# A change to a kernel

A Trainium2 kernel in raw Bass. Each change is traced through the code before it is run; then its result is given, and at the end why.

## The inputs

From the reference program:

~~~python
D_MODEL = 1024
BATCH = 1
SEQ = 1024
DEPTH = 1
GRID_W = 64
CTX_LEN = 256
H_A = 8
KV_A = 2
G_A = H_A // KV_A
DH_A = 64
WINDOW = 128
BLOCK = 128
BAND = BLOCK + 2 * WINDOW
H_B = 8
NOPE_B = 64
ROPE_B = 32
V_B = 64
Q_RANK = 384
KV_RANK = 256
MLA_SCALE = (NOPE_B + ROPE_B) ** -0.5
W_QA = H_A * DH_A
W_KA = KV_A * DH_A
W_VA = KV_A * DH_A
IN_WIDTHS = (W_QA, W_KA, W_VA, Q_RANK, KV_RANK, ROPE_B)
IN_DIM = sum(IN_WIDTHS)
SPLIT_POINTS = tuple(int(v) for v in np.cumsum(IN_WIDTHS)[:-1])
MIX_DIM = H_A * DH_A + H_B * V_B
N_EXPERTS = 16
CAP_FACTOR = 2
D_FF = 512
ROPE_BASE = 10000.0
EPS = 1e-6
CHUNK = 64
GDN_HEADS = 4
GDN_DK = 128
GDN_DV = 128
GDN_CONV = 4
ATT_HEADS = 8
ATT_DH = 64
ATT_BAND = 9
REL_CLIP = 128
D_FF_2 = 2816
FFN_CONV = 3
KEY_A = GDN_HEADS * GDN_DK
VAL_A = GDN_HEADS * GDN_DV
WIDTH_B = ATT_HEADS * ATT_DH
IN_SIZES = (KEY_A, KEY_A, VAL_A, VAL_A, GDN_HEADS, GDN_HEADS,
            WIDTH_B, WIDTH_B, WIDTH_B, D_MODEL, D_MODEL)
D_IN = sum(IN_SIZES)
def setup_inputs(seed=0):
    out = dict(first_inputs(seed))
    for name, value in second_inputs(seed + 1).items():
        if name != "x":
            out[name + "_2"] = value
    return out
def setup_inputs(seed=0):
    import zlib
    import numpy as np
    out = dict(_drawn_inputs(seed))
    spreads = {}
    factors = {'ctx': 2.696,
     'b_mod': 6.66,
     'norm_attn': 8.0,
     'norm_ffn': 6.896,
     'sink': 8.0,
     'q_norm': 8.0,
     'kv_norm': 8.0,
     'w_q_up': 2.856,
     'norm_mix_w_2': 4.714,
     'gdn_norm_w_2': 7.558,
     'norm_ffn_w_2': 13.36,
     'conv_ffn_b_2': 14.256,
     'norm_final_w_2': 7.48,
     'rel_bias_2': 3.419}
    for name, (base, spread) in spreads.items():
        noise = np.random.default_rng([zlib.crc32(name.encode()), seed]).standard_normal(out[name].shape)
        drawn = base * np.exp(spread * noise) if base else spread * noise
        out[name] = __import__('jax').numpy.asarray(drawn.astype(out[name].dtype))
    for name, factor in factors.items():
        out[name] = (out[name] * factor).astype(out[name].dtype)
    return out
~~~

## The kernel

This version passes the check below. Parts that the changes do not touch are left out, as marked.

~~~python
import numpy as np
import concourse.bass as bass
from concourse import mybir
F32 = mybir.dt.float32
BF16 = mybir.dt.bfloat16
U32 = mybir.dt.uint32
I32 = mybir.dt.int32
ALU = mybir.AluOpType
ACT = mybir.ActivationFunctionType
AX = mybir.AxisListType
P = 128
D = 1024
KD = D // P
SEQ, CTX = 1024, 256
NT, NC = SEQ // P, CTX // P
NK = NT + NC
BANK = 512
EPS = 1e-6
NEG = -1e30
HA, GA_, DA = 8, 4, 64
HB, NOPE, ROPE, VB_ = 8, 64, 32, 64
QKB = NOPE + ROPE
QR, KVR = 384, 256
# ... lines 24 to 26 left out
NE, CAP, FF = 16, 128, 512
KF = FF // P
GH, GDK = 4, 128
CHUNK = 64
HS, DS = 8, 64
LEAD = 512
# ... lines 33 to 36 left out
        self.eng, self.sem, self.n = eng, sem, 0
    def put(self, ins):
        ins.then_inc(self.sem, 1)
        self.n += 1
# ... lines 41 to 48 left out
        self.ps = nc.alloc_psum_tensor("banks", [P, 8 * BANK], F32)
# ... lines 50 to 52 left out
    def sem(self, name):
        self.mine.append(self.nc.alloc_semaphore(name))
        return self.mine[-1]
    def kept_sem(self, name):
        return self.nc.alloc_semaphore(name)
# ... lines 58 to 61 left out
    def area(self, name, at, *shape, dtype=F32, parts=P):
        n = int(np.prod(shape)) * (2 if dtype == BF16 else 4) // 4
        assert at + n <= self.words, (name, at, n, self.words)
        return self.nc.alloc_sbuf_tensor_at(name, [parts, *shape], dtype, offset=self.base + 4 * at)
    def bank(self, b, n=BANK):
        return self.ps[:, BANK * b:BANK * b + n]
# ... lines 68 to 82 left out
        def _(act):
            for i in range(0, len(groups), 2):
                pieces, target, scale, shift = groups[i]
                act.wait_ge(tp, i + 1)
                src = c.ps[0:target.shape[0], BANK * (i % 8):BANK * (i % 8) + P * len(pieces)]
                nc.scalar.activation(target, src, ACT.Identity, scale=1.0 if scale is None else scale,
                                     bias=0.0 if shift is None else shift).then_inc(by_act, 1)
# ... lines 90 to 104 left out
        last = nc.tensor.matmul(out[32 * (q % 4):32 * (q % 4) + 32, :], silu[:, q, :], w[:, q, :], start=q < 4, stop=q >= 4, skip_group_check=True)
# ... lines 106 to 109 left out
    cleared, silu, sums, copied, columns, link, scales = (c.sem(f"mod_{s}") for s in ("cleared", "silu", "sums", "copied", "columns", "link", "scales"))
    squared, rooted, inverted, normed, turned, by_act, by_dve = (
        c.sem(f"rows_{s}") for s in ("squared", "rooted", "inverted", "normed", "turned", "by_act", "by_dve"))
# ... lines 113 to 195 left out
    mm, vec, copied, sq, scaled, sd, rs, link, turn = (c.sem(f"in_{s}") for s in
                                                       ("product", "rotated", "copied", "squares", "scaled", "root", "recip", "banks", "link"))
    squared, rooted, inverted, normed, turned, by_act, by_dve = (
        c.sem(f"late_rows_{s}") for s in ("squared", "rooted", "inverted", "normed", "turned", "by_act", "by_dve"))
# ... lines 200 to 210 left out
    def factors(i):
        t0, n, q = groups[i]
        return (k.scale_a if t0 < NT else k.scale_ac)[:, q:q + 1], k.mod[:, q, t0 // NT:t0 // NT + 1]
# ... lines 214 to 318 left out
            def turned_out(slot):
                i = 2 * slot + 1
                dve.wait_ge(turned, i + 1)
                scale, shift = factors(i)
                nc.vector.tensor_scalar(target(i), bank_of(i), scale, shift, ALU.mult, ALU.add).then_inc(by_dve, 1)
# ... lines 324 to 363 left out
            def turned_out(slot):
                i = 2 * slot
                act.wait_ge(turned, i + 1)
                scale, shift = factors(i)
                nc.scalar.activation(target(i), bank_of(i), ACT.Identity, scale=scale, bias=shift).then_inc(by_act, 1)
# ... lines 369 to 403 left out
    mm, act_done, vec, kr, link = (c.sem(f"up{which}_{s}") for s in ("product", "copied", "rotated", "shared", "link"))
# ... lines 405 to 458 left out
            def _(pool):
                src = k.kr_key[:, :, :].unsqueeze(2).to_broadcast([P, NK, HB, ROPE])
                for t in range(n):
                    nc.gpsimd.tensor_copy(k.b_tok[:, t, :, NOPE:QKB], src[:, t]).then_inc(kr, 1)
                pool.wait_ge(kr, n)
# ... lines 464 to 466 left out
        self.masks, self.sink, self.bias = masks, sink, bias
        self.tiles = len(values[0])
def attend_pairs(c, k, name, pairs, bufs, bias_in=None, before=None):
    nc = c.nc
    scored, apart, negmax, exped, sunk, inverted, evened, turned, out_act, out_dve, mixed, taken, link = (
        c.sem(f"{name}_{s}") for s in ("scored", "apart", "negmax", "exped", "sunk", "inverted", "evened", "turned", "out_act", "out_dve",
                                       "mixed", "taken", "link"))
# ... lines 474 to 488 left out
        at = SET * BANK * (u % 2) + e * second(u) + a
        return c.ps[:, at:at + m]
    def both(u):
        at = SET * BANK * (u % 2)
# ... lines 493 to 506 left out
        at = BANK * (TURN + use_of_piece[g] % 2)
# ... lines 508 to 511 left out
    with nc.Block(no_gpsimd_drain=True) as block:
# ... lines 513 to 577 left out
        def _(dve):
# ... lines 579 to 586 left out
            for s in range(-2, n + 1):
                u = s + 2
                if u < n:
# ... lines 590 to 597 left out
                    else:
# ... lines 599 to 603 left out
                        for e in range(2):
                            step.put(nc.vector.tensor_tensor_reduce(out=pre[:, u % 2, e, 0:m], in0=scores(u, e, 0, m), in1=pair.bias[e],
                                                                    scale=1.0, scalar=NEG, op0=ALU.add, op1=ALU.max,
                                                                    accum_out=st[:, 0, e:e + 1]))
# ... lines 608 to 620 left out
        def _(pool):
            for s, pair in enumerate(pairs):
                m = P * pair.tiles
                pool.wait_ge(inverted, s + 1)
                for e in range(2):
                    nc.gpsimd.tensor_tensor(prob[:, s % 3, e, 0:m], prob[:, s % 3, e, 0:m], col[:, s % 4, 0, e:e + 1].to_broadcast([P, m]),
                                            ALU.mult).then_inc(evened, 1)
        @block.scalar
        def _(act):
            for s in range(-2, n):
# ... lines 631 to 633 left out
                if u < n:
                    pair, st = pairs[u], col[:, u % 4]
                    act.wait_ge(negmax, u + 1)
                    if pair.sink is not None:
                        nc.scalar.activation(st[:, 4, :], st[:, 3, :], ACT.Exp).then_inc(sunk, 1)
                    if u >= 3:
                        act.wait_ge(turned, of_pair[u - 3][-1] + 1)
                    m = P * pair.tiles
# ... lines 642 to 648 stand in the diff
    prob, probT, col = bufs
    n, W, HALF = 2 * len(heads), NK * P, NK // 2
# ... lines 651 to 654 left out
        at = W * (u % 2)
# ... lines 656 to 662 left out
        at = BANK * (TURN + (3 * u + i) % 2)
        return c.ps[:, at:at + P * PART[i][1]]
    def turned_out(eng, u, i):
        if i == 1:
            eng.wait_ge(out_dve, u + 1)
        else:
            eng.wait_ge(out_act, 2 * u + (1 if i == 0 else 2))
    def place(u, i):
# ... lines 671 to 678 stand in the diff
                g = 3 * u + i
                if g >= 2:
                    turned_out(pe, (g - 2) // 3, (g - 2) % 3)
# ... lines 682 to 686 left out
            def mix(p, half):
# ... lines 688 to 694 left out
                for j in range(HALF * half, HALF * half + HALF):
                    for e in range(2):
                        last = nc.tensor.matmul(out[64 * e:64 * e + 64, :], heads[p].values[e][j],
                                                probT[:, p % 2, e, P * j:P * j + P], start=j == 0, stop=j == NK - 1,
                                                skip_group_check=True)
                if half == 1:
                    last.then_inc(mixed, 1)
# ... lines 702 to 749 left out
        def _(act):
            for s in range(-2, n):
# ... lines 752 to 757 left out
                if u < n:
# ... lines 759 to 762 left out
                    nc.scalar.activation(prob[:, u % 3, :], scores(u), ACT.Exp, bias=st[:, 0, u % 2:u % 2 + 1],
                                         accum_out=st[:, 1, u % 2:u % 2 + 1]).then_inc(exped, 1)
# ... lines 765 to 767 left out
def first_attention(c, k, d, upto=99):
    nc = c.nc
    g = lambda t: list(range(t, t + 4))
    F = k.F
# ... lines 772 to 775 left out
    k.junk = k.tmp
    k.w_in_in = [c.sem(f"w_in_in{i}") for i in range(3)]
    k.w_out_in = [c.kept_sem(f"w_out_in{i}") for i in range(2)]
    k.late_in = c.sem("late_constants_in")
    k.tile_in = [c.kept_sem(f"tile_in{t}") for t in range(NK)]
# ... lines 781 to 810 left out
    k.OT = c.area("OT", F + 38832, KD, SEQ)
    bufs = (c.area("prob", F + 30464, 3, 2, 5 * P), c.area("probT", F + 34304, 2, 10 * P), c.area("softmax_columns", F + 36864, 4, 5, 2), None)
# ... lines 813 to 816 left out
    for j in range(4):
        for qt in range(NT):
# ... lines 819 to 834 left out
            pairs.append(Pair([k.qT_a[64 * e:64 * e + 64, j, P * qt:P * qt + P] for e in range(2)], keys,
                              [[k.v_a[:, t, 64 * e:64 * e + 64] for t in tiles] for e in range(2)],
                              k.OT[:, j, P * qt:P * qt + P], masks,
# ... lines 838 to 844 stand in the diff
    transpose_groups(c, "turn_qb", groups, k.ident)
    k.v_b = c.area("v_b", F + 14400, NK, 512)
    project_up(c, k, d, "kv")
    k.kT_b = c.area("kT_b", F + 19520, HB, NK * P, parts=QKB)
    groups = [([k.b_tok[:, t, h, :] for t in ts], k.kT_b[:, h, P * ts[0]:P * ts[0] + P * len(ts)], None, None)
              for ts in ([0, 1, 2, 3], [4, 5, 6, 7], [8, 9]) for h in range(HB)]
    transpose_groups(c, "turn_kb", groups, k.ident)
    bufs = (c.area("prob_b", F + 5440, 3, NK * P), c.area("probT_b", F + 9280, 2, 2, NK * P), c.area("softmax_columns_b", F, 4, 3, 2))
# ... lines 853 to 867 stand in the diff
    x1, xn, h2T, junk, stat = k.x1, k.xn, k.h2T, k.junk, k.stat
# ... lines 869 to 876 stand in the diff
        @block.sync
# ... lines 878 to 897 stand in the diff
            sp.dma_start(wd[1][:, :, :], d["w_down"][1]).then_inc(k.wd_in[1], 16)
            sp.wait_ge(slab_summed, 2)
            sp.wait_ge(y_out, 16 * NT)
            sp.dma_start(wg[2][:, :, :], d["w_gate"][2]).then_inc(k.wg_in[2], 16)
            sp.dma_start(wu[2][:, :, :], d["w_up"][2]).then_inc(k.wg_in[2], 16)
# ... lines 903 to 916 stand in the diff
                if t:
                    pe.wait_ge(h_by_act, t)
                    pe.wait_ge(h_by_dve, t)
                for q in range(KD):
                    last = nc.tensor.transpose(c.ps[:, 4 * BANK + P * q:4 * BANK + P * q + P], xn[:, t % 4, P * q:P * q + P], k.ident[:, :])
                last.then_inc(turned, 1)
            def rate(t):
                pe.wait_ge(h_by_act, t + 1)
                pe.wait_ge(h_by_dve, t + 1)
# ... lines 926 to 929 left out
                for q in range(KD):
                    last = nc.tensor.matmul(rated_rows(t)[32 * (q % 4):32 * (q % 4) + 32, :], k.w_router[:, q, :], h2T[:, t % 2, q, :],
                                            start=q < 4, stop=q >= 4, skip_group_check=True)
                last.then_inc(rated, 1)
            def pick(t):
# ... lines 935 to 962 stand in the diff
                nc.tensor.matmul(c.bank(2 + i), k.ident[:, :], k.gate_f[:, BANK * i:BANK * i + BANK], start=True, stop=False)
                nc.tensor.matmul(c.bank(2 + i), k.pick_all[:, :], k.gate_part[i][:, :], start=False, stop=True).then_inc(gate_made, 1)
            pe.wait_ge(ranked, 1)
            for i, (at, src) in enumerate(((0, vals), (0, idxf), (32, rev[0]), (32, rev[1]))):
# ... lines 967 to 969 left out
        def _(act):
            def turned_out(t):
                act.wait_ge(turned, t + 1)
                if t >= 2:
                    act.wait_ge(rated, t - 1)
                for q in range(4):
                    last = nc.scalar.activation(h2T[:, t % 2, q, :], c.ps[:, 4 * BANK + P * q:4 * BANK + P * q + P], ACT.Identity,
                                                scale=k.scale_f[:, q:q + 1], bias=k.mod[:, 16 + q, 0:1])
                last.then_inc(h_by_act, 1)
            def exponents(b):
                act.wait_ge(shifted, b + 1)
                a = aff[:, :, 32 * b:32 * b + NE]
                nc.scalar.activation(a, a, ACT.Exp).then_inc(exped, 1)
            def routed_out(t):
                act.wait_ge(rated, t + 1)
# ... lines 985 to 1006 stand in the diff
                act.wait_ge(slab_summed, i + 1)
                nc.scalar.activation(k.gate_part[i][:, :], c.bank(i), ACT.Identity).then_inc(slab_out, 1)
            for i in range(2):
                act.wait_ge(gate_made, i + 1)
                nc.scalar.activation(k.gate_f[:, BANK * i:BANK * i + BANK], c.bank(2 + i), ACT.Identity).then_inc(gate_out, 1)
# ... lines 1012 to 1029 stand in the diff
                    dve.wait_ge(rated, t - 1)
                for q in range(4, 8):
                    last = nc.vector.tensor_scalar(h2T[:, t % 2, q, :], c.ps[:, 4 * BANK + P * q:4 * BANK + P * q + P], k.scale_f[:, q:q + 1],
                                                   k.mod[:, 16 + q, 0:1], ALU.mult, ALU.add)
                last.then_inc(h_by_dve, 1)
            def normed_tile(t):
                dve.wait_ge(rooted, t + 1)
                nc.vector.reciprocal(stat[:, 2, t:t + 1], stat[:, 1, t:t + 1]).then_inc(inverted, 1)
                dve.wait_ge(inverted, t + 1)
# ... lines 1039 to 1041 left out
                nc.vector.tensor_scalar(xn[:, t % 4, :], x1[:, t, :], stat[:, 2, t:t + 1], None, ALU.mult).then_inc(normed, 1)
            def soften(b, part):
                a, s = aff[:, :, 32 * b:32 * b + NE], cols[:, :, 4 * b:4 * b + 4]
                wide = lambda x: x.unsqueeze(2).to_broadcast([P, 4, NE])
                if part == 0:
                    dve.wait_ge(logits, 4 * b + 4)
# ... lines 1048 to 1052 left out
                else:
                    dve.wait_ge(exped, b + 1)
                    step(nc.vector.reduce_sum(s[:, 1, :], a, AX.X))
# ... lines 1056 to 1084 stand in the diff
            step(nc.vector.tensor_copy(idxf[0:NE, :], idxs[0:NE, :]))
            dve.sem_inc(ranked, 1)
            dve.wait_ge(listed, 4)
# ... lines 1088 to 1095 left out
def experts(c, k, d):
# ... lines 1097 to 1101 left out
    wg, wu, wd = k.expert_w
    with nc.Block(no_gpsimd_drain=True) as block:
        @block.sync
        def _(sp):
            sp.dma_start(k.norm_rows[:, :], d["norm_final"]).then_inc(k.norm_rows_in, 16)
            for e in range(3, NE):
                sp.wait_ge(s["hidden"], e - 2)
                sp.dma_start(wg[e % 3][:, :, :], d["w_gate"][e]).then_inc(k.wg_in[e % 3], 16)
# ... lines 1110 to 1221 left out
                nc.vector.tensor_tensor(h[:, :], c.bank(3), act_out[:, :], ALU.mult).then_inc(s["gated"], 1)
# ... lines 1223 to 1227 left out
def join_blocks(c, k, d, loads, x, xw, junk, stat, hT, w_z, w_ba, ring, ring_in, ba_rows, z, w_v, T, T3):
    nc = c.nc
    squared, weighed, weighed_sq, rooted, inverted, scaled, passed, rooted2, inverted2, normed, turned, by_act, by_dve = (
        c.sem(f"join_{s}") for s in ("squared", "weighed", "weighed_squared", "rooted", "inverted", "scaled", "passed", "rooted2", "inverted2",
                                     "normed", "turned", "by_act", "by_dve"))
    x_out, mix_in = [c.sem(f"x2_out{i}") for i in range(NT)], c.sem("norm_mix_in")
    rows_summed, ba_made, ba_out, ba_picked = c.sem("z_rows_summed"), c.sem("ba_made"), c.sem("ba_out"), c.sem("ba_picked")
    product, copied, gated, stored = (c.sem(f"z_{s}") for s in ("product", "copied", "weighed", "stored"))
    B11, B12, B21, B22 = (hT[:, 4 * a:4 * a + 4, BANK * b:BANK * b + BANK] for a in range(2) for b in range(2))
    with nc.Block(no_gpsimd_drain=True) as block:
# ... lines 1238 to 1262 left out
            def roots(t):
                act.wait_ge(squared, t + 1)
                nc.scalar.activation(stat[:, 1, t:t + 1], stat[:, 0, t:t + 1], ACT.Sqrt, bias=k.eps[:, 0:1]).then_inc(rooted, 1)
# ... lines 1266 to 1268 left out
            def turned_out(t):
                act.wait_ge(turned, t + 1)
                for q in range(4):
                    last = nc.scalar.activation(hT[:, q, P * t:P * t + P], turned_at(t, q), ACT.Identity, scale=k.norm_mix[:, q:q + 1])
                last.then_inc(by_act, 1)
# ... lines 1274 to 1319 left out
            def turned_out(t):
                dve.wait_ge(turned, t + 1)
                if t == 0:
                    dve.wait_ge(mix_in, 16)
                for q in range(4, KD):
                    last = nc.vector.tensor_scalar(hT[:, q, P * t:P * t + P], turned_at(t, q), k.norm_mix[:, q:q + 1], None, ALU.mult)
                last.then_inc(by_dve, 1)
# ... lines 1327 to 1354 left out
        def _(pe):
            def turn(t):
# ... lines 1357 to 1396 left out
def first_experts(c, k, d):
    nc, F = c.nc, k.F
    k.x1 = c.area("x1", F + 9216, NT, D)
    k.xn = c.area("xn", F + 17408, 4, D)
    k.h2T = c.area("h2T", F + 21504, 2, KD, P)
    at = F + 23552
    k.route = (c.area("aff", at, 4, 32 + NE), c.area("affT", at + 192, BANK, parts=32 + NE), c.area("top_vals", at + 704, CAP, parts=32 + NE),
               c.area("top_idx", at + 832, CAP, dtype=U32, parts=32 + NE), c.area("top_idx_f", at + 960, CAP, parts=32 + NE),
               [c.area(f"turned_back{i}", at + 1088 + 128 * i, CAP, parts=32 + NE) for i in range(2)], c.area("route_cols", at + 1344, 3, NT),
               c.area("pairs", at + 1368, 6, NE))
    k.w_router, k.rated, k.pick16 = c.area("w_router", at + 1464, KD, 32), c.area("rated_rows", at + 1720, 2, P), c.area("pick16", at + 1976, NE)
# ... lines 1408 to 1413 stand in the diff
    k.y_dram = nc.dram_tensor("expert_sums", (SEQ, D), F32).ap()
    k.norm_rows_in = c.kept_sem("norm_rows_in")
    k.wg_in, k.wd_in = [c.sem(f"wg_in{i}") for i in range(3)], [c.sem(f"wd_in{i}") for i in range(3)]
# ... lines 1417 to 1425 left out
    k.w_z, k.w_z_in = c.area("w_z", F + 5680, KD, 512), c.kept_sem("w_z_in")
# ... lines 1427 to 1434 left out
class Filler:
# ... lines 1436 to 1438 left out
        self.product, self.copied = c.sem("side_product"), c.sem("side_copied")
# ... lines 1440 to 1443 left out
        at = max(self.points.values(), default=0)
# ... lines 1445 to 1447 left out
    def multiply(self, pe, key):
        nc = self.c.nc
        while self.n < self.points[key]:
            f, half, q = self.n // 16, self.n // 8 % 2, self.n % 8
# ... lines 1452 to 1462 left out
    def copy_out(self, act, key):
        nc = self.c.nc
        while 8 * (self.out + 1) <= self.points[key]:
            u = self.out
            f, half = u // 2, u % 2
# ... lines 1468 to 1483 left out
def delta_features(c, k, d, hT, w, w_in, qv, kT, v_tile, acc, u, sq, T, T3, S, part, rows, w_v):
    nc = c.nc
    rows_out, picked = c.sem("feat_rows_out"), c.sem("feat_picked")
    made, w_summed, first_out, corner_out, combined, tapped, conv, ready, squared, summed = (
        c.sem(f"feat_{s}") for s in ("product", "w_summed", "first_out", "corner_out", "combined", "tapped", "convolved", "ready", "squared",
                                     "summed"))
    K, N, H = 4, 6, BANK
    B11, B21, B22 = (hT[:, 4 * a:4 * a + 4, H * b:H * b + H] for a, b in ((0, 0), (1, 0), (1, 1)))
    T1, T2, T4 = (T[:, i, :, :] for i in range(3))
    BANK_OF = {1: 0, 6: 1, 7: 2, 2: 0, 5: 3, 3: 4, 4: 5}
    FREED = (None, 1, 2, 4, 5, 6)
    ORDER = (1, 6, 7, 2, 5, 3, 4)
# ... lines 1496 to 1503 left out
        flat, at = qv[:, :, :, :, :].rearrange("p h t r n -> p (h t r n)"), 2 * P * (NT * h + t0) - CHUNK
        last = 2 * P * (NT * h + NT - 1) + CHUNK
# ... lines 1506 to 1512 left out
    def factors(f, m):
        return {1: (block_of(f, 0, 0), B11), 2: (block_of(f, 0, 1), B21), 3: (sum_of(f, 2), B22), 4: (block_of(f, 1, 1), T4),
                5: (sum_of(f, 0), T1), 6: (sum_of(f, 1), T2), 7: (block_of(f, 1, 0), T3[:, :, :])}[m]
# ... lines 1516 to 1518 left out
        at = (2 * f + g) * K + K - 1 - j
# ... lines 1520 to 1522 left out
        def _(sp):
            for f in range(2, N):
                sp.wait_ge(made, 7 * (f - 1))
                sp.dma_start(w[f % 2][:, :, :], d["w_feat"][f]).then_inc(w_in[f % 2], 16)
# ... lines 1527 to 1650 left out
def delta_tokens(c, k, d, hT, w_v, v, qv, kT, v_tile, kd, kbg, vb, rows, fill):
    nc = c.nc
    rows_link = c.sem("first_rows_link")
    linear, exped, logged, gated, sums, exponents, scaled = (c.sem(f"gates_{s}") for s in ("linear", "exp", "log", "gate", "sums", "exponents",
                                                                                          "scaled"))
    copied, turned, used, stored, link = (c.sem(f"tokens_{s}") for s in ("copied", "turned", "used", "stored", "link"))
    product = k.v_made
    G = k.gates
    T = NT * GH
# ... lines 1660 to 1665 left out
        def _(sp):
            for f in range(2):
                fill.load_weights(sp, f)
            for t in range(NT):
                sp.wait_ge(copied, t + 1)
                sp.dma_start(k.v_dram[t], v[:, t, :]).then_inc(stored, 16)
            sp.wait_ge(stored, 16 * NT)
# ... lines 1673 to 1700 left out
        def _(pool):
            step = Chain(pool, rows_link)
            pool.wait_ge(exponents, 1)
            decay_rows(nc, k, step, *rows, 0)
            decay_rows(nc, k, step, *rows, 1)
# ... lines 1706 to 1772 left out
    spread, made, exps, exps_q, paired, at, placed, masked, one, base, t1, t1_out, z, sub, fin, uv_out, wt_out, link = (
        c.sem(f"inv_{s}") for s in ("spread", "made", "decay", "decay_q", "paired", "rows", "placed", "masked", "first", "base", "t1", "t1_out",
                                    "z", "sub", "final", "uv_out", "wt_out", "link"))
# ... lines 1776 to 1778 left out
    def bank(t, b, n=W):
        return c.bank(3 * (t % 2) + b, n)
# ... lines 1781 to 1796 left out
        def _(sp):
            for r in range(2):
                sp.dma_start(k.gates[C * r:C * r + C, G_IN, :], k.gates[C - C * r:2 * C - C * r, G_Q, :]).then_inc(gates_turned, 16)
            for f in range(5):
                fill.load_weights(sp, f + 2)
                fill.store(sp, f)
# ... lines 1803 to 1941 left out
def delta_scan(c, k, qv, kd, PT, UV, S, Sg, Us, o, tq, z, fill, gates_turned):
    nc = c.nc
    wq, us, ku, st, sg, ot, link = (c.sem(f"scan_{s}") for s in ("wq", "u", "ku", "state", "decayed", "out", "link"))
    N = SEQ // CHUNK
# ... lines 1946 to 1948 left out
        def _(sp):
            for t in range(NT):
                for r in range(2):
                    sp.dma_start(z[CHUNK * r:CHUNK * r + CHUNK, t], k.z_dram[t, CHUNK - CHUNK * r:2 * CHUNK - CHUNK * r]).then_inc(k.z_in, 16)
            fill.load_weights(sp, 7)
            fill.store(sp, 5)
# ... lines 1955 to 1975 left out
        def _(act):
            fill.copy_out(act, ("scan", N - 1))
# ... lines 1978 to 2005 left out
def gated_norm(c, k, o, z, tmp, cols, oaT, loads, fill):
    nc = c.nc
    sums, rooted, link, made, turned, out = (c.sem(f"gnorm_{s}") for s in ("sums", "root", "link", "made", "turned", "out"))
    T = NT * GH
# ... lines 2010 to 2012 left out
        def _(sp):
            for i in range(2):
                sp.wait_ge(fill.stored[i], 16 * 3)
            for f in range(6):
                sp.dma_start(fill.qkT[:, f, :], k.qk_dram[f]).then_inc(fill.loaded, 16)
            for dst, src, s in loads:
                sp.dma_start(dst, src).then_inc(s, 16)
# ... lines 2020 to 2057 left out
def mix_branches(c, k, d, hT, aT, bT, big, small, S, T, Ta, Tb, part, pr, sig, w_o, x, slot, xn, norm_row, stat, junk, hT3, ffn_w, WT, copies):
    nc = c.nc
    G, N = 8, 16
    s_in = [c.sem(f"branch_s_in{i}") for i in range(2)]
    made, rows_summed, w_summed, first_out, corner_out, combined, opened, scaled, mixed = (
        c.sem(f"branch_{s}") for s in ("product", "rows_summed", "w_summed", "first_out", "corner_out", "combined", "opened", "scaled", "mixed"))
    w_o_in, row_in = [c.sem(f"w_out_2_in{i}") for i in range(2)], c.sem("norm_row_in")
    w_o_summed, t_summed, made_o, copied_o, added = (c.sem(f"out_{s}") for s in ("w_summed", "t_summed", "product", "copied", "added"))
    squared, rooted, inverted, normed, turned, by_act, by_dve, stored = (
        c.sem(f"x3_{s}") for s in ("squared", "rooted", "inverted", "normed", "turned", "by_act", "by_dve", "stored"))
    H = BANK
    BANK_OF = {1: 0, 6: 1, 7: 2, 2: 0, 5: 3, 3: 4, 4: 5}
    FREED = (None, 1, 2, 4, 5, 6)
    ORDER = (1, 6, 7, 2, 5, 3, 4)
# ... lines 2072 to 2077 left out
    def row_sums(g):
        return [(T if g < G else Ta if g < 12 else Tb)[:, i, :, :] for i in range(3)]
# ... lines 2080 to 2095 left out
    def factors(g, m):
        B11, B12, B21, B22 = blocks(g)
        T1, T2, T4 = row_sums(g)
        return {1: (block_of(g, 0, 0), B11), 2: (block_of(g, 0, 1), B21), 3: (sum_of(g, 2), B22), 4: (block_of(g, 1, 1), T4),
                5: (sum_of(g, 0), T1), 6: (sum_of(g, 1), T2), 7: (block_of(g, 1, 0), B12)}[m]
    def ready(g, m):
        return 7 * g + ORDER.index(m) + 1
    PAIRS, USED = NT // 2, 10
# ... lines 2104 to 2263 left out
            def turned_out(n):
                t = TILES[n]
                act.wait_ge(turned, n + 1)
                nc.scalar.activation(hT3[:, 0:4, P * t:P * t + P], c.bank(4).rearrange("p (q n) -> p q n", q=4), ACT.Identity).then_inc(by_act, 1)
# ... lines 2268 to 2320 left out
            def add(g, f):
                at = 2 * (g - 12) + f
                dve.wait_ge(scaled, 2 * (g - G) + f + 1)
                nc.vector.tensor_tensor(sig[:, at, :], sig[:, at, :], sig[:, 8 + at, :], ALU.add).then_inc(mixed, 1)
# ... lines 2325 to 2335 left out
            def turned_out(n):
                t = TILES[n]
                dve.wait_ge(turned, n + 1)
                nc.vector.tensor_copy(hT3[:, 4:8, P * t:P * t + P], c.bank(5).rearrange("p (q n) -> p q n", q=4)).then_inc(by_dve, 1)
# ... lines 2340 to 2421 left out
def ffn_up(c, k, d, hT, raw, L1, L2, X2, act, acc, u, corners, T, part, chain, down):
    nc = c.nc
    NP, H, Q, ENDING, SUMMED, RING = NF2 // 2, BANK, BANK // 2, 4, 6, 8
# ... lines 2425 to 2445 left out
    def added(p, m, n):
        return COMBINED * p + ADDED_AT[m] + n
# ... lines 2448 to 2937 left out
    def put(name, *shape, dtype=F32):
        n = int(np.prod(shape)) * (2 if dtype == BF16 else 4) // 4
        t = c.area("s_" + name, at[0], *shape, dtype=dtype)
        at[0] += -(-n // 8) * 8
        return t
# ... lines 2943 to 3009 left out
        def _(pe):
            pe.wait_ge(fill.loaded, 16 * 6)
            pe.wait_ge(h_in[0], 16 * NT)
# ... lines 3013 to 3113 left out
    def put(name, *shape, dtype=F32, parts=P):
        n = int(np.prod(shape)) * (2 if dtype == BF16 else 4) // 4
        t = c.area(name, at[0], *shape, dtype=dtype, parts=parts)
        at[0] += -(-n // 8) * 8
        return t
# ... lines 3119 to 3226 left out
~~~

## The check

Each version is built for the chip and then run in the instruction-level simulator with its race detector on. The run must end, and the outputs must be finite and agree with the reference within bounds. A version can fail by a data race, a semaphore race, a deadlock, NaN or inf, wrong values, a read of memory that it has not written, or a refusal by the build. The simulator fills memory that was never written with NaN and refuses most reads of bytes that still belong to an earlier tile.

## Change 1, to the kernel above

~~~diff
--- before.py
+++ after.py
@@ -642,7 +642,7 @@
                     for e in range(2):
                         nc.scalar.activation(prob[:, u % 3, e, 0:m], scores(u, e, 0, m) if pre is None else pre[:, u % 2, e, 0:m],
                                              ACT.Exp, bias=st[:, 1, e:e + 1], accum_out=st[:, 2, e:e + 1]).then_inc(exped, 1)
-def attend_latent(c, k, name, heads, bufs, before=None):
+def attend_latent(c, k, name, heads, bufs, d):
     nc = c.nc
     scored, negmax, exped, evened, turned, out_act, out_dve, mixed, taken, link = (
         c.sem(f"{name}_{s}") for s in ("scored", "negmax", "exped", "evened", "turned", "out_act", "out_dve", "mixed", "taken", "link"))
@@ -671,8 +671,19 @@
         a, m = PART[i]
         return probT[:, (u // 2) % 2, u % 2, P * a:P * (a + m)]
     with nc.Block(no_gpsimd_drain=True) as block:
-        if before is not None:
-            block.sync(before)
+        @block.sync
+        def _(sp):
+            sp.dma_start(k.w_out[0], d["w_out"][0]).then_inc(k.w_out_in[0], 16)
+            sp.wait_ge(mixed, n // 4)
+            sp.dma_start(k.w_out[1], d["w_out"][1]).then_inc(k.w_out_in[1], 16)
+        @block.gpsimd
+        def _(pool):
+            for half in range(2):
+                pool.wait_ge(k.w_out_in[half], 16)
+                row = k.gate_a[:, BANK * half:BANK * half + BANK].unsqueeze(1).to_broadcast([P, 2, BANK])
+                for q in range(0, KD, 2):
+                    w = k.w_out[half][:, q:q + 2, :]
+                    nc.gpsimd.tensor_tensor(w, w, row, ALU.mult).then_inc(k.w_out_gated, 1)
         @block.tensor
         def _(pe):
             def turn(u, i):
@@ -838,7 +849,8 @@
                               k.sink[:, :].rearrange("p (e j) -> p j e", e=2)[:, j, :]))
     attend_pairs(c, k, "window", pairs, bufs, before=up_weights)
     k.b_tok = c.area("b_tok", F + 6720, NK, HB, QKB)
-    k.qT_b = c.area("qT_b", F + 30464, HB, SEQ, parts=QKB)
+    qT_and_w = c.area("qT_b_and_w_out", F + 30464, HB, SEQ)
+    k.qT_b = qT_and_w[0:QKB, :, :]
     project_up(c, k, d, "q")
     groups = [([k.b_tok[:, t, h, :] for t in g(t0)], k.qT_b[:, h, P * t0:P * t0 + BANK], QKB ** -0.5, None)
               for t0 in (0, 4) for h in range(HB)]
@@ -853,15 +865,15 @@
     heads = [Pair([k.qT_b[:, 2 * i + e, P * qt:P * qt + P] for e in range(2)], [k.kT_b[:, 2 * i + e, :] for e in range(2)],
                   [[k.v_b[:, t, 64 * (2 * i + e):64 * (2 * i + e) + 64] for t in range(NK)] for e in range(2)],
                   k.OT[:, 4 + i, P * qt:P * qt + P]) for i in range(HB // 2) for qt in range(NT)]
-    k.w_out = [c.area("w_out0", F + 1024, KD, BANK), c.area("w_out1", F + 5120, KD, BANK)]
-    def out_weights(sp):
-        sp.dma_start(k.w_out[0][:, :, :], d["w_out"][0]).then_inc(k.w_out_in[0], 16)
-    attend_latent(c, k, "latent", heads, bufs, before=out_weights)
+    k.w_out = [c.area("w_out0", F + 1024, KD, BANK)[:, :, :],
+               qT_and_w[:, 0:HB // 2, :].rearrange("p h n -> p (h n)").rearrange("p (q n) -> p q n", n=BANK)]
+    k.w_out_gated = c.kept_sem("w_out_gated")
+    attend_latent(c, k, "latent", heads, bufs, d)
 def mix_and_route(c, k, d):
     nc = c.nc
-    product, gated, summed, squared, rooted, inverted, normed, turned, h_by_act, h_by_dve, logits = (
-        c.sem(f"mix_{s}") for s in ("product", "gated", "summed", "squared", "rooted", "inverted", "normed", "turned", "h_by_act", "h_by_dve",
-                                    "logits"))
+    product, first_out, combined, w_summed, rows_summed, squared, rooted, inverted, normed, turned, h_by_act, h_by_dve, logits = (
+        c.sem(f"mix_{s}") for s in ("product", "first_out", "combined", "w_summed", "rows_summed", "squared", "rooted", "inverted", "normed",
+                                    "turned", "h_by_act", "h_by_dve", "logits"))
     shifted, exped, soft, lists, ranked, listed, link = (
         c.sem(f"route_{s}") for s in ("shifted", "exped", "soft", "lists", "ranked", "listed", "link"))
     xn_out, y_out, router_in = [c.sem(f"xn_out{i}") for i in range(4)], c.sem("x1_out"), c.sem("router_in")
@@ -869,8 +881,27 @@
     aff, affT, vals, idxs, idxf, rev, cols, sel = k.route
     wg, wu, wd = k.expert_w
     rated, rows_out = c.sem("route_rated"), c.sem("route_rows_out")
-    slab_in, slab_summed, slab_out, gate_made, gate_out = (c.sem(f"gate_f_{s}") for s in ("slab_in", "summed", "copied", "made", "out"))
+    slab_in = [c.sem(f"gate_f_slab_in{i}") for i in range(2)]
+    slab_summed, slab_out, gate_made, gate_out = (c.sem(f"gate_f_{s}") for s in ("summed", "copied", "made", "out"))
     NR = CAP // 8
+    NPAIR, ORDER, COMBINED = NT // 2, (1, 2, 6, 5, 3, 7, 4), 10
+    BANK_OF = {1: 0, 2: 0, 6: 1, 5: 2, 3: 3, 7: 1, 4: 3}
+    B11, B12, B21, B22 = (k.w_out[half][:, 4 * low:4 * low + 4, :] for low in range(2) for half in range(2))
+    T1, T2, T4 = k.mix_T12[:, 0], k.mix_T12[:, 1], k.mix_T4[:, :, :]
+    def rows_of(t, low):
+        return k.OT[:, 4 * low:4 * low + 4, P * t:P * t + P]
+    def row_sums(p, i):
+        return k.mix_S[:, p % 2, i]
+    def factors(p, m):
+        a, b = 2 * p, 2 * p + 1
+        return {1: (rows_of(a, 0), B11), 2: (rows_of(a, 1), B21), 3: (row_sums(p, 2), B22), 4: (rows_of(b, 1), T4),
+                5: (row_sums(p, 0), T1), 6: (row_sums(p, 1), T2), 7: (rows_of(b, 0), B12)}[m]
+    def made(p, m):
+        return 7 * p + ORDER.index(m) + 1
+    def added(p, n):
+        return COMBINED * p + n
+    def complete(t):
+        return added(t // 2, 5 if t % 2 == 0 else 10)
     def rated_rows(t):
         return c.bank(7 - t // 4)[:, BANK // 2 + P * (t % 2):BANK // 2 + P * (t % 2) + P]
     with nc.Block(no_gpsimd_drain=True) as block:
@@ -878,20 +909,23 @@
         def _(sp):
             for t in range(NT):
                 sp.dma_start(x1[:, t, :], d["x"][0, P * t:P * t + P, :]).then_inc(k.tile_in[t], 16)
-            sp.dma_start(k.w_out[1][:, :, :], d["w_out"][1]).then_inc(k.w_out_in[1], 16)
             sp.dma_start(k.w_router[:, :, :], d["w_router"]).then_inc(router_in, 16)
             sp.dma_start(k.pick16[:, :], d["pick16"]).then_inc(router_in, 16)
-            sp.dma_start(wg[0][:, :, :], d["w_gate"][0]).then_inc(k.wg_in[0], 16)
-            sp.dma_start(wu[0][:, :, :], d["w_up"][0]).then_inc(k.wg_in[0], 16)
-            sp.dma_start(wd[0][:, :, :], d["w_down"][0]).then_inc(k.wd_in[0], 16)
-            sp.wait_ge(product, NT)
-            sp.dma_start(k.gate_slab[0][:, :, :], d["w_mod"][10]).then_inc(slab_in, 16)
-            for t in range(NT):
+            def rows_out_of(t):
                 sp.wait_ge(normed, t + 1)
                 sp.dma_start(k.xn_dram[P * t:P * t + P, :], xn[:, t % 4, :]).then_inc(xn_out[t % 4], 16)
                 sp.dma_start(k.y_dram[P * t:P * t + P, :], x1[:, t, :]).then_inc(y_out, 16)
-            sp.wait_ge(product, 2 * NT)
-            sp.dma_start(k.gate_slab[1][:, :, :], d["w_mod"][11]).then_inc(slab_in, 16)
+            for t in range(NT - 2):
+                rows_out_of(t)
+            sp.wait_ge(product, 7 * NPAIR)
+            for i in range(2):
+                sp.dma_start(k.gate_slab[i][:, :, :], d["w_mod"][10 + i]).then_inc(slab_in[i], 16)
+            sp.wait_ge(combined, COMBINED * NPAIR)
+            sp.dma_start(wg[0][:, :, :], d["w_gate"][0]).then_inc(k.wg_in[0], 16)
+            for t in range(NT - 2, NT):
+                rows_out_of(t)
+            sp.dma_start(wu[0][:, :, :], d["w_up"][0]).then_inc(k.wg_in[0], 16)
+            sp.dma_start(wd[0][:, :, :], d["w_down"][0]).then_inc(k.wd_in[0], 16)
             sp.dma_start(wg[1][:, :, :], d["w_gate"][1]).then_inc(k.wg_in[1], 16)
             sp.dma_start(wu[1][:, :, :], d["w_up"][1]).then_inc(k.wg_in[1], 16)
             sp.wait_ge(slab_summed, 1)
@@ -903,14 +937,37 @@
             sp.dma_start(wd[2][:, :, :], d["w_down"][2]).then_inc(k.wd_in[2], 16)
             for i in range(4):
                 sp.wait_ge(xn_out[i], 16 * (NT // 4))
+        @block.gpsimd
+        def _(pool):
+            pool.wait_ge(k.w_out_gated, KD)
+            for p in range(NPAIR):
+                n, a, b = 4 * p, 2 * p, 2 * p + 1
+                if p >= 2:
+                    pool.wait_ge(product, 7 * (p - 1))
+                nc.gpsimd.tensor_tensor(row_sums(p, 0), rows_of(b, 0), rows_of(b, 1), ALU.add).then_inc(rows_summed, 1)
+                pool.wait_ge(rows_summed, n + 1)
+                nc.gpsimd.tensor_tensor(row_sums(p, 1), row_sums(p, 0), rows_of(a, 0), ALU.subtract).then_inc(rows_summed, 1)
+                nc.gpsimd.tensor_tensor(rows_of(b, 0), rows_of(a, 0), rows_of(b, 0), ALU.subtract).then_inc(rows_summed, 1)
+                pool.wait_ge(rows_summed, n + 2)
+                nc.gpsimd.tensor_tensor(row_sums(p, 2), rows_of(a, 1), row_sums(p, 1), ALU.subtract).then_inc(rows_summed, 1)
+            pool.wait_ge(rows_summed, 4 * NPAIR)
         @block.tensor
         def _(pe):
-            def mix(half, t):
-                i = NT * half + t
-                if i >= 4:
-                    pe.wait_ge(gated, i - 3)
-                for q in range(KD):
-                    last = nc.tensor.matmul(c.bank(i % 4), k.OT[:, q, P * t:P * t + P], k.w_out[half][:, q, :], start=q == 0, stop=q == KD - 1)
+            def mix(p, m):
+                if m == 2:
+                    pe.wait_ge(first_out, p + 1)
+                elif m in (7, 4):
+                    pe.wait_ge(combined, added(p, {7: 2, 4: 5}[m]))
+                elif p:
+                    pe.wait_ge(combined, added(p - 1, {1: 1, 6: 6, 5: 8, 3: 10}[m]))
+                if m in (5, 6, 7, 3):
+                    pe.wait_ge(rows_summed, 4 * p + {5: 1, 6: 2, 7: 3, 3: 4}[m])
+                if m in (5, 6, 7, 4):
+                    pe.wait_ge(w_summed, {5: 1, 6: 2, 7: 3, 4: 4}[m])
+                x, w = factors(p, m)
+                for q in range(4):
+                    last = nc.tensor.matmul(c.bank(BANK_OF[m]), x[:, q, :], w[:, q, :], start=q == 0 and m != 2, stop=q == 3,
+                                            skip_group_check=True)
                 last.then_inc(product, 1)
             def turn(t):
                 pe.wait_ge(normed, t + 1)
@@ -935,28 +992,43 @@
                 pe.wait_ge(rows_out, t + 1)
                 nc.tensor.matmul(c.bank(6 + t // 4)[:, NE * (t % 4):NE * (t % 4) + NE], k.rated[:, t % 2, :], k.pick16[:, :], start=True, stop=True,
                                  skip_group_check=True).then_inc(logits, 1)
-            pe.wait_ge(k.w_out_in[0], 16)
-            for t in range(NT):
-                mix(0, t)
-            pe.wait_ge(k.w_out_in[1], 16)
-            pe.wait_ge(router_in, 32)
-            for t in range(NT + 3):
-                if t < NT:
-                    mix(1, t)
-                if 0 <= t - 3 < NT:
-                    pick(t - 3)
-                if 0 <= t - 1 < NT:
-                    turn(t - 1)
-                if 0 <= t - 2 < NT:
-                    rate(t - 2)
+            pe.wait_ge(k.w_out_gated, KD)
+            for p in range(NPAIR):
+                mix(p, 1)
+                if p:
+                    turn(2 * p - 2)
+                mix(p, 2)
+                mix(p, 6)
+                if p:
+                    turn(2 * p - 1)
+                mix(p, 5)
+                if p == 1:
+                    pe.wait_ge(router_in, 32)
+                if p:
+                    rate(2 * p - 2)
+                mix(p, 3)
+                if p:
+                    pick(2 * p - 2)
+                mix(p, 7)
+                if p:
+                    rate(2 * p - 1)
+                mix(p, 4)
+                if p:
+                    pick(2 * p - 1)
+            turn(NT - 2)
+            turn(NT - 1)
+            rate(NT - 2)
+            pick(NT - 2)
+            rate(NT - 1)
+            pick(NT - 1)
             pe.wait_ge(soft, 2)
             for j in range(4):
                 last = nc.tensor.transpose(c.ps[0:32 + NE, 6 * BANK + P * j:6 * BANK + P * j + P], aff[:, j, :], k.ident[:, :])
             last.then_inc(lists, 1)
             for i in range(2):
-                pe.wait_ge(slab_in, 16 * (i + 1))
+                pe.wait_ge(slab_in[i], 16)
                 if i == 0:
-                    pe.wait_ge(summed, 2 * NT)
+                    pe.wait_ge(combined, COMBINED * NPAIR)
                 mod_sums(nc, c.bank(i), k.silu_c, k.gate_slab[i]).then_inc(slab_summed, 1)
             for i in range(2):
                 pe.wait_ge(slab_out, i + 1)
@@ -985,22 +1057,30 @@
                 if t >= 2:
                     act.wait_ge(logits, t - 1)
                 nc.scalar.activation(k.rated[:, t % 2, :], rated_rows(t), ACT.Identity).then_inc(rows_out, 1)
-            for t in range(NT + 1):
+            def roots(t):
+                act.wait_ge(combined, complete(t))
                 if t:
-                    turned_out(t - 1)
-                if t >= 2:
-                    routed_out(t - 2)
-                if t < NT:
-                    act.wait_ge(summed, NT + t + 1)
-                    if t:
-                        act.wait_ge(squared, t)
-                    nc.scalar.activation(junk[:, :], x1[:, t, :], ACT.Square, scale=D ** -0.5, accum_out=stat[:, 0, t:t + 1]).then_inc(squared, 1)
-                    act.wait_ge(squared, t + 1)
-                    nc.scalar.activation(stat[:, 1, t:t + 1], stat[:, 0, t:t + 1], ACT.Sqrt, bias=k.eps[:, 0:1]).then_inc(rooted, 1)
-                if t == 6:
-                    exponents(0)
-                if t == 7:
-                    nc.scalar.activation(cols[:, 2, 0:1], k.eps[:, 0:1], ACT.Exp)
+                    act.wait_ge(squared, t)
+                nc.scalar.activation(junk[:, :], x1[:, t, :], ACT.Square, scale=D ** -0.5, accum_out=stat[:, 0, t:t + 1]).then_inc(squared, 1)
+                act.wait_ge(squared, t + 1)
+                nc.scalar.activation(stat[:, 1, t:t + 1], stat[:, 0, t:t + 1], ACT.Sqrt, bias=k.eps[:, 0:1]).then_inc(rooted, 1)
+            for p in range(NPAIR):
+                act.wait_ge(product, made(p, 1))
+                if p >= 2:
+                    act.wait_ge(combined, added(p - 2, 9))
+                nc.scalar.activation(k.mix_part[:, p % 2, :], c.bank(0), ACT.Identity).then_inc(first_out, 1)
+                if p:
+                    turned_out(2 * p - 2)
+                    turned_out(2 * p - 1)
+                    routed_out(2 * p - 2)
+                roots(2 * p)
+                if p:
+                    routed_out(2 * p - 1)
+                roots(2 * p + 1)
+            turned_out(NT - 2)
+            exponents(0)
+            turned_out(NT - 1)
+            routed_out(NT - 2)
             routed_out(NT - 1)
             exponents(1)
             for i in range(2):
@@ -1012,18 +1092,9 @@
         @block.vector
         def _(dve):
             step = Chain(dve, link)
-            def mixed(half, t):
-                i = NT * half + t
-                at = slice(BANK * half, BANK * half + BANK)
-                tmp = k.tmp[:, BANK * (i % 2):BANK * (i % 2) + BANK]
-                if half == 0:
-                    dve.wait_ge(k.tile_in[t], 16 * 2)
-                dve.wait_ge(product, i + 1)
-                if i >= 2:
-                    dve.wait_ge(summed, i - 1)
-                nc.vector.tensor_tensor(tmp, c.bank(i % 4), k.gate_a[:, at], ALU.mult).then_inc(gated, 1)
-                dve.wait_ge(gated, i + 1)
-                nc.vector.tensor_tensor(x1[:, t, at], tmp, x1[:, t, at], ALU.add).then_inc(summed, 1)
+            def add(out, x, y, op, after):
+                dve.wait_ge(combined, after)
+                nc.vector.tensor_tensor(out, x, y, op).then_inc(combined, 1)
             def turned_out(t):
                 dve.wait_ge(turned, t + 1)
                 if t >= 2:
@@ -1056,29 +1127,56 @@
                     step(nc.vector.reciprocal(s[:, 1, :], s[:, 1, :]))
                     nc.vector.tensor_tensor(a, a, wide(s[:, 1, :]), ALU.mult).then_inc(soft, 1)
             step(nc.vector.memset(aff[:, :, :], 0.0))
-            for t in range(NT):
-                mixed(0, t)
-            for t in range(NT + 1):
-                if t < NT:
-                    mixed(1, t)
-                if t:
-                    turned_out(t - 1)
-                if t < NT:
-                    normed_tile(t)
-                if t == 6:
+            dve.wait_ge(k.w_out_gated, KD)
+            nc.vector.tensor_tensor(T1, B12, B11, ALU.subtract).then_inc(w_summed, 1)
+            dve.wait_ge(w_summed, 1)
+            nc.vector.tensor_tensor(T2, B22, T1, ALU.subtract).then_inc(w_summed, 1)
+            nc.vector.tensor_tensor(B12, B22, B12, ALU.subtract).then_inc(w_summed, 1)
+            dve.wait_ge(w_summed, 2)
+            nc.vector.tensor_tensor(T4, T2, B21, ALU.subtract).then_inc(w_summed, 1)
+            low, high = slice(0, BANK), slice(BANK, D)
+            for p in range(NPAIR):
+                a, b, part = x1[:, 2 * p, :], x1[:, 2 * p + 1, :], k.mix_part[:, p % 2, :]
+                if p:
+                    turned_out(2 * p - 2)
+                dve.wait_ge(k.tile_in[2 * p], 16 * 2)
+                dve.wait_ge(product, made(p, 2))
+                nc.vector.tensor_tensor(a[:, low], a[:, low], c.bank(0), ALU.add).then_inc(combined, 1)
+                dve.wait_ge(first_out, p + 1)
+                dve.wait_ge(product, made(p, 6))
+                nc.vector.tensor_tensor(part, part, c.bank(1), ALU.add).then_inc(combined, 1)
+                if p:
+                    turned_out(2 * p - 1)
+                add(a[:, high], a[:, high], part, ALU.add, added(p, 2))
+                dve.wait_ge(product, made(p, 5))
+                add(a[:, high], a[:, high], c.bank(2), ALU.add, added(p, 3))
+                if p == NPAIR - 1:
                     soften(0, 0)
-                if t == 7:
-                    soften(0, 1)
+                dve.wait_ge(product, made(p, 3))
+                add(a[:, high], a[:, high], c.bank(3), ALU.add, added(p, 4))
+                dve.wait_ge(product, made(p, 7))
+                add(part, part, c.bank(1), ALU.add, added(p, 3))
+                normed_tile(2 * p)
+                dve.wait_ge(k.tile_in[2 * p + 1], 16 * 2)
+                add(b[:, high], b[:, high], part, ALU.add, added(p, 6))
+                add(b[:, high], b[:, high], c.bank(2), ALU.add, added(p, 7))
+                add(b[:, low], b[:, low], part, ALU.add, added(p, 6))
+                dve.wait_ge(product, made(p, 4))
+                add(b[:, low], b[:, low], c.bank(3), ALU.subtract, added(p, 9))
+                if p == NPAIR - 1:
+                    turned_out(NT - 2)
+                normed_tile(2 * p + 1)
+            turned_out(NT - 1)
+            soften(0, 1)
             soften(1, 0)
             soften(1, 1)
             dve.wait_ge(lists, 1)
-            step(nc.vector.tensor_copy(affT[:, :], c.bank(6)[0:32 + NE, :]))
             for r in range(NR):
-                top = vals[:, 8 * r:8 * r + 8]
-                step(nc.vector.max(top, affT[:, :]))
-                step.put(nc.vector.max_index(idxs[:, 8 * r:8 * r + 8], top, affT[:, :]))
+                top, left = vals[:, 8 * r:8 * r + 8], affT[:, :] if r else c.bank(6)[0:32 + NE, :]
+                step(nc.vector.max(top, left))
+                step.put(nc.vector.max_index(idxs[:, 8 * r:8 * r + 8], top, left))
                 if r < NR - 1:
-                    step(nc.vector.match_replace(affT[:, :], top, affT[:, :], -1.0))
+                    step(nc.vector.match_replace(affT[:, :], top, left, -1.0))
             step.wait()
             step.put(nc.vector.tensor_copy(rev[0][32:32 + NE, :], vals[32:32 + NE, ::-1]))
             step.put(nc.vector.tensor_copy(rev[1][32:32 + NE, :], idxs[32:32 + NE, ::-1]))
@@ -1408,6 +1506,8 @@
     k.junk = c.area("route_junk", k.rope_at, D)
     k.gate_slab, k.gate_part = [c.area(f"gate_slab{i}", F + a, KD, BANK) for i, a in enumerate((1024, 5120))], [c.area("gate_part0", k.silu_rows_at + 392, BANK),
                                                                                                          c.area("gate_part1", k.rope_at + D, BANK)]
+    k.mix_T12, k.mix_T4 = c.area("w_out_sums", F + 5120, 2, 4, BANK), c.area("w_out_sums4", F + 25600, 4, BANK)
+    k.mix_S, k.mix_part = c.area("OT_sums", F + 34560, 2, 3, 4, P), c.area("mix_part", F + 27648, 2, BANK)
     k.valT = c.area("valT", F + 37888, NE)
     k.idxT = c.area("idxT", F + 37904, NE, dtype=U32)
     k.xn_dram = nc.dram_tensor("xn_rows", (SEQ, D), F32).ap()
~~~

### Trace

1. Hunks in the diff's order.
 - `attend_latent`: takes `d`. Its sync stream loads `k.w_out[0]`, waits `mixed >= n // 4`, then loads `k.w_out[1]`. A gpsimd stream scales both by `gate_a` and increments `w_out_gated`.
 - `first_attention`: `qT_b` becomes partitions 0:96 of a 128-partition area at F+30464, and `w_out[1]` is laid over its first four heads.
 - `mix_and_route` setup: new semaphores, two `slab_in`, Winograd operand tables, banks 0 to 3.
 - SP: slab, `wg[0]`, `wu[0]`, `wd[0]` loads moved.
 - Pool: row sums into `mix_S`, and in place into OT.
 - PE: seven products per tile pair, with turn/rate/pick interleaved.
 - ACT: copy of bank 0, `roots`, new order.
 - DVE: weight sums, ten combines per pair, `soften` moved, first top-8 round read from bank 6.
 - `first_experts`: `mix_T12`, `mix_T4`, `mix_S`, `mix_part`.

2. Does the DMA into `w_out[1]` hit live queries? There are 4*8 = 32 pairs, so n = 64 and n // 4 = 16. `mixed` rises once per pair (`if half == 1`). Pairs 0 to 15 have i = 0, 1, which are heads 0 to 3. The overlay `qT_and_w[:, 0:HB // 2, :]` is those heads, words 30464 to 34560. Pair 16 onward reads heads 4 and up, from 34560. Pair 15's mix follows its scores through exp and transpose, so 16 covers every reader.

3. Other latent areas: `w_out0` 1024..5120, `prob_b` 5440..9280, `probT_b` ..14400, `v_b` ..19520, `kT_b` ..29760, q area 30464..38656, OT from 38832. All are disjoint. The rearranged overlay is 4*1024 = 8*512 contiguous words, so the [P, 8, 512] view is sound.

4. Gating. Each half gives 4 increments, total 8 = KD, and each waits for its DMA's full 16. All operands are in SBUF, which GpSimd may use. The old code multiplied token rows by `gate_a[:, at]`, so every partition holds the same row. Multiplying weight columns by it is equivalent. The rest of the latent streams is left out (lines 702 to 749), so whether Pool had other work there is not visible.

5. Algebra. A11, A12 are tile a low/high; A21, A22 are tile b. The comprehension over `low`, then `half`, gives B11, B12, B21, B22 correctly. Pool: S1 = A21+A22, S2 = S1-A11, A21 := A11-A21, S4 = A12-S2. DVE: T1 = B12-B11, T2 = B22-T1, B12 := B22-B12, T4 = T2-B21. Combines: C11 = M1+M2; part = M1+M6; C12 = part+M5+M3; part += M7; C22 = part+M5; C21 = part-M4. These are Winograd's formulas, signs included.

6. In-place writes. `A21 :=` comes after `rows_summed >= n + 1`, so S1 has read it. `B12 :=` comes after `w_summed >= 1`. Can n+2 be met by the third Pool instruction before the second? Each core takes its share in order and an instruction signals only when all eight are done, so the second signals first. Each core also works on its own partitions. PE waits 1, 2, 3, 4 for m = 5, 6, 7, 3. Reuse of `mix_S` at p = 2 waits `product >= 7`, all of pair 0.

7. Banks. Pair 0: m=1 fills bank 0 with start at q=0. ACT copies it and raises `first_out`. m=2 waits `first_out >= 1` and accumulates with no start, where the bits are still set by m=1; the skill's PSUM page allows a synchronised read of a partial sum. m=7 reuses bank 1 after combine 2, which read M6. m=4 reuses bank 3 after combine 5, which read M3. Pair 1: m=1 waits 1, m=6 waits 6 (M7 read), m=5 waits 8 (M5's second read), m=3 waits 10 (M4 read). Pair 3 has the same offsets at 20. Every reader is covered.

8. DVE dependencies. Combine 6 rewrites part after 3 read it; 7 and 9 wait 6; 8 waits 7; 10 waits 9. ACT refills part p%2 at p = 2 after `added(0, 9)` = 9, its last reader. `complete` is 10p+5 for tile a and 10p+10 for tile b, when both halves are finished. `tile_in >= 32` comes before the first access to each tile.

9. Cycle at a middle pair, p = 2? PE: m1, turn(2?) needs correcting: the calls are turn(2p-2) = turn(2) and turn(3), which need normed 3 and 4, both given by DVE in pair 1. ACT reaches roots(4) after routed_out(2), fed by PE's rate(2), issued after m5. PE's pick(2) needs rows_out 3, which ACT gives before roots(4). rate(3) needs earlier turned_outs. pick(3) needs routed_out(3), after roots(4), whose combined 25 needs m3, already issued. No cycle.

10. Last pair. rate(4) moves to bank 6, where logits 0 to 3 sit. Lines 926 to 929 inside `rate` are left out. If they wait on `shifted`, does the new order close? On the printed lines, `soften(0, 0)` needs logits 4 from pick(3) in pair 2 and product m5, issued before rate(4). It comes before DVE waits for m3. On those lines that closes. DVE's turned_out(6), before normed_tile(7), needs turn(6), which needs normed 7 and pick(5), whose routed_out(5) needs only roots(6), combined 35. turn(7) then needs normed 8 and h_by 7. rate(6), pick(6), rate(7), pick(7) follow, with ACT in matching order. `exponents(0)` needs only `shifted`.

11. SP. rows_out_of(0..5) need normed 6, given by pair 2. Then product 28 frees `w_out0` and T12 (5120..9216) for the slabs. The weight-sum readers precede those products through `w_summed`. `wg[0]`, `wu[0]`, `wd[0]` come after combined 40, when T4 (25600..27648), part (..28672), `w_out1` and `mix_S` (34560..37632) are all dead, wherever the unprinted expert buffers lie among them. The same wait covers `wg[1]`, `wu[1]`. Tile 2 and 3's xn stores, needed for slots 2 and 3, are issued before the slab wait.

12. New areas. Route data ends at 23552+1976+16 = 25544, below T4. T12 ends at 9216 where x1 begins. `mix_S` starts at 34560 where `w_out1` ends, and ends below valT at 37888. All are written before they are read.

13. Slab tail. `mod_sums` writes banks 0 and 1 after combined 40, and each slab has its own semaphore, so counts cannot mix.

14. Top-8, r = 0. `left` is bank 6, rows 0:48, 512 columns, matching `affT`. VectorE may take one PSUM tensor, and each of these has one. `match_replace` then writes all of `affT` before r = 1 reads it. After `lists`, PE goes to banks 0 to 3 and waits `ranked` before the transposes that follow.

15. Weighing. No printed line gives a race or a cycle. fp32 Winograd adds slight rounding before routing, a small risk of a changed pick. The riskiest new access is the weight DMA over `qT_b`, closed by `sp.wait_ge(mixed, n // 4)`. Next is rate(4) against `soften(0, 0)`, whose guard is unprinted but whose placement admits it. The forecast is a pass.

Verdict before the run: it passes the check (chance of passing: 84 in 100).

### Result

The version passed the check. It also gave the right result on a Trainium2 chip.

## Why change 1 passed

A near version failed with a data race:

~~~text
PsumBankConflict: PSUM bank conflict (core 0): Activation READ(banks) and the earlier PE WRITE(banks) both use PSUM bank 7, partitions 0-31, and nothing orders them: the earlier instruction is PE instruction #3181 and engine Activation is only synchronized with PE instructions through #3172.
Prior Instruction I-7645 :  PE Matmult out=[dt.float32@banks_set+3968:[[4096, 32], [1, 128]]] in=[dt.float32@h2T_7416_set+1536:[[2048, 128], [1, 128]], dt.float32@w_router_7426_set+128:[[256, 128], [1, 32]]] start_tensor_calc=False stop_tensor_calc=True tile_size=(128, 32) tile_position=(0, 0) 
[cut]
~~~

From that version to this one (the hunks that bear on the fault; 5 others are left out):

~~~diff
--- before.py
+++ after.py
@@ -1008,8 +1009,8 @@
                 mix(p, 3)
                 if p:
-                    rate(2 * p - 1)
+                    pick(2 * p - 2)
                 mix(p, 7)
                 if p:
-                    pick(2 * p - 2)
+                    rate(2 * p - 1)
                 mix(p, 4)
                 if p:
~~~

The tightest place is bank 7 (bank 6 from tile 4), where `rated_rows(t)` puts an even and an odd tile side by side. ACT reads one with `nc.scalar.activation(k.rated[:, t % 2, :], rated_rows(t), ...)` while PE fills the other. ACT's own wait, `act.wait_ge(rated, t + 1)`, orders it after tile t's matmuls only. What keeps PE back is `pick(2 * p - 2)`, which begins with `pe.wait_ge(rows_out, t + 1)` and here stands before `rate(2 * p - 1)`.

The near version issued `rate(2 * p - 1)` straight after `mix(p, 3)` and picked later. The message's output offset 3968 = 7*512 + 384 is an odd tile below 4; h2T +1536 and w_router +128 give q = 4. Counting back from #3181: five matmuls of that rate, then four of `mix(p, 3)`, reach #3172, the last matmul of the even tile's rate. That is exactly how far ACT was synchronised, so its read is `routed_out` of the even tile.

The deciding rule is the skill's PSUM page: guard by bank and quadrant, since different columns still collide. The message applies it. The kernel before the change was protected alike: `pick(t - 3)` preceded `rate(t - 2)`.

The trace in hindsight. The forecast was right, but no step tested the closest risk. Step 9 used "pick(2) needs rows_out 3" only to exclude a cycle; it did not ask whether PE's next rate shares a bank with ACT's read. Step 7 stopped at banks 0 to 3. Step 15 named the weight DMA as riskiest.

Step 10 is false in "routed_out(5) needs only roots(6), combined 35": it also waits `rated` 6 and `logits` 4. Both are met by rate(5) and the earlier picks, so no cycle follows.

Step 4 and step 10 left doubts on unprinted lines, Pool's other latent work and the guard inside `rate`. The simulator pass settles them for the simulator; the chip run showed a right result.

To carry over. When matmuls are interleaved anew, check for each PSUM bank and quadrant holding two tiles' results that PE waits for the other engine's read of the first before it writes the second, or that the reader waits for both, even at other columns; the reader's wait on the first product alone does not do this.
